# A change to a kernel

A Trainium2 kernel in Tile. Each change is traced through the code before it is run; then its result is given, and at the end why.

## The inputs

From the reference program:

~~~python
D_MODEL = 1024
BATCH = 1
SEQ = 1024
DEPTH = 1
CHUNK = 64
HEAD_DIM = 64
A_HEADS = 4
A_LEFT_CHUNKS = 8
A_MAX_REL = 128
B_HEADS = 4
C_HEADS = 4
IDX_HEADS = 4
IDX_DIM = 64
TOPK_MAX = 256
N_BRANCH = 3
MIX_W = 256
D_FF = 2816
CONV_W = 3
Q_BLOCK = 128
ROPE_THETA = 10000.0
EPS = 1e-6
NEG = -1e30
COL_SIZES = (MIX_W, MIX_W, MIX_W,
             MIX_W, MIX_W, MIX_W, B_HEADS,
             MIX_W, HEAD_DIM, HEAD_DIM,
             IDX_HEADS * IDX_DIM, IDX_DIM, IDX_HEADS,
             N_BRANCH * D_MODEL)
N_IN = sum(COL_SIZES)
kernel_name = "hybrid_streaming_encoder"
_drawn_inputs = setup_inputs
def setup_inputs(seed: int = 0) -> dict:
    key = jax.random.key(seed)
    ks = jax.random.split(key, 16)
    f32 = jnp.float32
    nrm = lambda k, shape, s: jax.random.normal(k, shape, f32) * s
    return {
        'x': nrm(ks[0], (BATCH, SEQ, D_MODEL), 1.0),
        'c': nrm(ks[1], (BATCH, D_MODEL), 1.0),
        'w_ada': nrm(ks[2], (DEPTH, D_MODEL, 6 * D_MODEL), D_MODEL ** -0.5),
        'b_ada': nrm(ks[3], (DEPTH, 6 * D_MODEL), 0.01),
        'norm_g': 1.0 + nrm(ks[4], (DEPTH, 4, D_MODEL), 0.05),
        'w_in': nrm(ks[5], (DEPTH, D_MODEL, N_IN), D_MODEL ** -0.5),
        'b_gate': nrm(ks[6], (DEPTH, N_BRANCH, D_MODEL), 0.01),
        'rel_table': nrm(ks[7], (DEPTH, A_HEADS, 2 * A_MAX_REL + 1), 0.2),
        'b_forget': jax.random.uniform(ks[8], (DEPTH, B_HEADS), f32, 1.0, 4.0),
        'w_branch': nrm(ks[9], (DEPTH, N_BRANCH, MIX_W, D_MODEL), MIX_W ** -0.5),
        'w_out': nrm(ks[10], (DEPTH, D_MODEL, D_MODEL), D_MODEL ** -0.5),
        'w_up': nrm(ks[11], (DEPTH, D_MODEL, 2 * D_FF), D_MODEL ** -0.5),
        'conv_w': nrm(ks[12], (DEPTH, CONV_W, D_FF), CONV_W ** -0.5),
        'conv_b': nrm(ks[13], (DEPTH, D_FF), 0.01),
        'w_down': nrm(ks[14], (DEPTH, D_FF, D_MODEL), D_FF ** -0.5),
    }
def setup_inputs(seed=0):
    import zlib
    import numpy as np
    out = dict(_drawn_inputs(seed))
    spreads = {}
    factors = {'b_ada': 2.851, 'b_gate': 28.165, 'rel_table': 4.098, 'conv_b': 8.0}
    for name, (base, spread) in spreads.items():
        noise = np.random.default_rng([zlib.crc32(name.encode()), seed]).standard_normal(out[name].shape)
        drawn = base * np.exp(spread * noise) if base else spread * noise
        out[name] = __import__('jax').numpy.asarray(drawn.astype(out[name].dtype))
    for name, factor in factors.items():
        out[name] = (out[name] * factor).astype(out[name].dtype)
    return out
~~~

## The kernel

This version passes the check below. Parts that the changes do not touch are left out, as marked.

~~~python
from contextlib import ExitStack
import concourse.bass as bass
import concourse.tile as tile
from concourse import mybir
from concourse._compat import with_exitstack
F32 = mybir.dt.float32
F32R = mybir.dt.float32r
BF = mybir.dt.bfloat16
I32 = mybir.dt.int32
AF = mybir.ActivationFunctionType
OP = mybir.AluOpType
PSUM = bass.MemoryType.PSUM
DRAM = bass.MemoryType.DRAM
P = 128
S = 1024
D = 1024
KD = D // P
NB = S // P
HALF = 512
DH = 64
NF = 2816 // P
N_IN = 5320
TOPK = 256
EPS = 1e-6
N_RAW, N_E, N_K4, N_B4, N_STK, N_PT, N_BI, N_P4 = 3, 5, 9, 7, 4, 2, 1, 12
AHEAD = 1
N_T2 = 3
PRIO_S = 0
N_LATE = 2
D_AHEAD = 2
D_LOAD = 2
YG_POOL = (2, 2, 2, 2, 2, 2, 2, 1)
D_POOL = (2, 4, 5)
PRIO_N = 60
N_BANKS = {"d": 2, "s": 3, "n": 3}
N_EARLY = 12
RATE_IDX = 0.3
PRIO = 0
FPRIO = 30
PULLS = (1, 0.7, 0.7, 1.25, 1.25, 0, 0)
RATES = (0.45,) * 6
NEG = -1e30
C_QA, C_KA, C_VA = 0, 256, 512
C_QB, C_KB, C_VB, C_FB = 768, 1024, 1280, 1536
C_QC, C_KC, C_VC = 1540, 1796, 1860
C_QI, C_KI, C_WI, C_ZG = 1924, 2180, 2244, 2248
@with_exitstack
def encoder_layer(ctx: ExitStack, tc: tile.TileContext, x, w_ada, w_in, w_branch, w_out, w_up, w_down,
                  vec_a, vec_c, rel_pad, b_forget, cos_t, sin_t, out, dbg=None):
    nc = tc.nc
    act = nc.scalar
    dve = nc.vector
    pool = nc.gpsimd
    pe = nc.tensor
    def dump(name, ap):
        if dbg and name in dbg:
            nc.sync.dma_start(dbg[name], ap)
    const = ctx.enter_context(tc.tile_pool(name="const", bufs=1))
    hp = ctx.enter_context(tc.tile_pool(name="hp", bufs=2))
    rawp = ctx.enter_context(tc.tile_pool(name="rawp", bufs=N_RAW))
    w4p = ctx.enter_context(tc.tile_pool(name="w4p", bufs=4))
    k4p = ctx.enter_context(tc.tile_pool(name="k4p", bufs=N_K4))
    small = ctx.enter_context(tc.tile_pool(name="small", bufs=4))
    psum = ctx.enter_context(tc.tile_pool(name="psum", bufs=2, space=PSUM))
    dram = ctx.enter_context(tc.tile_pool(name="dram", bufs=1, space=DRAM))
    x1_spill = dram.tile([S, D], F32, name="x1_spill")
    y_spill = dram.tile([3, 2, P, S], F32, name="y_spill")
    qc_spill = dram.tile([2, P, S], F32, name="qc_spill")
    M_spill = dram.tile([KD, P, 2, S], F32, name="M_spill")
    u_spill = dram.tile([NF, P, S], F32, name="u_spill")
    gate_spill = dram.tile([N_EARLY, P, S], F32, name="gate_spill")
    hh = hp.tile([P, KD, S], F32R, tag="h", name="hh")
    hl = hp.tile([P, KD, S], F32R, tag="h", name="hl")
    def raw4(name, shape=(P, 1024), dt=F32):
        return rawp.tile(list(shape), dt, tag="raw", name=name, bufs=N_RAW)
    def e4(name, shape=(P, 1024), dt=F32):
        return rawp.tile(list(shape), dt, tag="e", name=name, bufs=N_E)
    def k4(name, dt=F32, shape=(P, 1024)):
        return k4p.tile(list(shape), dt, tag="k4", name=name)
    def w4(name, shape):
        return w4p.tile(list(shape), F32R, tag="w4", name=name)
    def bank(tag, name):
        return psum.tile([P, HALF], F32, tag=tag, name=name, bufs=N_BANKS[tag])
    def sm(name, cols=1, dt=F32):
        return small.tile([P, cols], dt, tag=f"sm{cols}", name=name, bufs=40 if cols == 1 else 6)
    scp = ExitStack()
    sc_pool = scp.enter_context(tc.tile_pool(name="scores", bufs=1))
    bf_b = sc_pool.tile([P, 4], F32, name="bf_b")
    far = sc_pool.tile([P, 4], F32, name="far")
    boot = ExitStack()
    bootp = boot.enter_context(tc.tile_pool(name="boot", bufs=1))
    va = bootp.tile([112, P], F32, name="va")
    nc.sync.dma_start(va, vec_a)
    vc = bootp.tile([88, P], F32, name="vc")
    nc.sync.dma_start(vc, vec_c)
    dist = bootp.tile([P, P], I32, name="dist")
    pool.iota(dist, pattern=[[1, P]], base=0, channel_multiplier=-1)
    summ = bootp.tile([P, P], I32, name="summ")
    pool.iota(summ, pattern=[[1, P]], base=-(P - 1), channel_multiplier=1)
    ident = const.tile([P, P], F32, name="ident")
    dve.tensor_scalar(ident, dist, 0.0, None, op0=OP.is_equal)
    cmask = sc_pool.tile([P, 2 * P], F32, name="cmask")
    flip, upper = cmask[:, 0:P], cmask[:, P:]
    dve.tensor_scalar(flip, summ, 0.0, None, op0=OP.is_equal)
    dve.tensor_scalar(upper, dist, 0.0, None, op0=OP.is_ge)
    ident_r = sc_pool.tile([P, P], F32R, name="ident_r")
    dve.tensor_scalar(ident_r, dist, 0.0, None, op0=OP.is_equal)
    future = sc_pool.tile([P, P], F32R, name="future")
    dve.tensor_scalar(future, dist, 0.0, NEG, op0=OP.is_gt, op1=OP.mult)
    ones = sc_pool.tile([P, P], F32, name="ones")
    dve.memset(ones, 1.0)
    one = const.tile([P, 1], F32, name="one")
    dve.memset(one, 1.0)
    mhalf = const.tile([P, 1], F32, name="mhalf")
    dve.memset(mhalf, -0.5)
    cols = const.tile([P, 112], F32, name="cols")
    ccol = const.tile([P, 88], F32, name="ccol")
    pc = bank("n", "pc")
    pe.transpose(pc[:, 0:112], va, ident[0:112, 0:112])
    pe.transpose(pc[:, 128:216], vc, ident[0:88, 0:88])
    dve.tensor_copy(cols, pc[:, 0:112])
    dve.tensor_copy(ccol, pc[:, 128:216])
    boot.close()
    b_ada = cols[:, 0:48]
    norm_g = cols[:, 48:80]
    c_raw = cols[:, 80:88]
    gate_b = const.tile([P, 24], F32, name="gate_b")
    dve.tensor_scalar(gate_b, cols[:, 88:112], 0.5, None, op0=OP.mult)
    c_act = const.tile([P, KD], F32, name="c_act")
    act.activation(c_act, c_raw, AF.Tanh, scale=0.5)
    dve.scalar_tensor_tensor(c_act, c_act, 1.0, c_raw, op0=OP.add, op1=OP.mult)
    dve.tensor_scalar(c_act, c_act, 0.5, None, op0=OP.mult)
    mod = const.tile([P, 48], F32, name="mod")
    mod_b1 = const.tile([P, 48], F32, name="mod_b1")
    dve.tensor_copy(mod_b1, b_ada)
    for v in (1, 4):
        dve.tensor_scalar(mod_b1[:, v * 8:v * 8 + 8], b_ada[:, v * 8:v * 8 + 8], 1.0, None, op0=OP.add)
    mod_g = const.tile([P, 48], F32, name="mod_g")
    dve.memset(mod_g, 1.0)
    for v, g in ((1, 0), (2, 1), (4, 2), (5, 3)):
        dve.tensor_copy(mod_g[:, v * 8:v * 8 + 8], norm_g[:, g * 8:g * 8 + 8])
    def ada_load(srcs, alloc):
        wv = w_ada.rearrange("(k p) c -> p k c", p=P)
        raw = [alloc(f"ada_raw{g}", (P, 4, 2, P)) for g in range(2)]
        for g in range(2):
            ks_ = slice(4 * g, 4 * g + 4)
            if srcs[1] == srcs[0] + 1:
                nc.sync.dma_start(raw[g].rearrange("p k t c -> p k (t c)"), wv[:, ks_, srcs[0] * P:(srcs[0] + 2) * P])
            else:
                for j, u in enumerate(srcs):
                    nc.sync.dma_start(raw[g][:, :, j, :], wv[:, ks_, u * P:(u + 1) * P])
        return [raw[k // 4][:, k % 4] for k in range(KD)]
    def ada_steps(per_k):
        acc = small.tile([P, 2, 2, P], F32, tag="ada_acc", name="ada_acc", bufs=1)
        for k in range(KD):
            if k < 2:
                dve.tensor_scalar(acc[:, k], per_k[k], c_act[:, k:k + 1], None, op0=OP.mult)
            else:
                dve.scalar_tensor_tensor(acc[:, k % 2], per_k[k], c_act[:, k:k + 1], acc[:, k % 2],
                                         op0=OP.mult, op1=OP.add)
            yield acc
    def ada_end(srcs, acc):
        pm = bank("n", "ada_ps")
        for j, t in enumerate(srcs):
            for h in range(2):
                pe.matmul(pm[:, j:j + 1], acc[:, h, j], one, start=(h == 0), stop=(h == 1))
        for j, t in enumerate(srcs):
            last = dve.scalar_tensor_tensor(mod[:, t:t + 1], pm[:, j:j + 1], mod_b1[:, t:t + 1],
                                            mod_g[:, t:t + 1], op0=OP.add, op1=OP.mult)
        return last
    def ada_piece(srcs, per_k):
        for acc in ada_steps(per_k):
            pass
        ada_end(srcs, acc)
    def rstd_of(ss, name):
        v = sm(name)
        dve.tensor_scalar(v, ss, 1.0 / D, EPS, op0=OP.mult, op1=OP.add)
        r = sm(name + "r")
        pool.tensor_tensor(r, v, mhalf, op=OP.pow)
        return r
    def split(raw_ap, shape, name, eng=None, alloc=None):
        hi = (alloc or w4)(name + "h", shape)
        lo = (alloc or w4)(name + "l", shape)
        act.activation(hi, raw_ap, AF.Copy)
        (eng or dve).tensor_tensor(lo, raw_ap, hi.bitcast(F32), op=OP.subtract)
        return hi, lo
    def load_cols(w, c0, name, alloc=raw4, n=P):
        raw = alloc(name, (P, KD, P))
        nc.sync.dma_start(raw[:, :, 0:n], w[:, c0:c0 + n].rearrange("(k p) c -> p k c", p=P))
        return raw
    def mm_steps(o, wh, wl, hf):
        ts_ = slice(hf * HALF, (hf + 1) * HALF)
        for k in range(KD):
            if k:
                yield
            pe.matmul(o, wh[:, k], hh[:, k, ts_], start=(k == 0), stop=False)
            pe.matmul(o, wh[:, k], hl[:, k, ts_], start=False, stop=False)
            pe.matmul(o, wl[:, k], hh[:, k, ts_], start=False, stop=(k == KD - 1))
    def mm_feat(o, wh, wl, hf):
        for _ in mm_steps(o, wh, wl, hf):
            pass
    scores = {b: sc_pool.tile([P, P * (b + 1)], F32, name=f"sc{b}") for b in range(2, NB)}
    vC = sc_pool.tile([P, NB, DH], F32, name="vC")
    wi = sc_pool.tile([P, NB, 4], F32, name="wi")
    fb = sc_pool.tile([P, NB, 4], F32, name="fb")
    logf = sc_pool.tile([P, NB, 4], F32, name="logf")
    ab = sc_pool.tile([P, NB, 4], F32, name="ab")
# ... lines 208 to 210 left out
    b4p = p1.enter_context(tc.tile_pool(name="b4p", bufs=N_B4))
    def b4(name, shape=(P, 1024), dt=F32):
        return b4p.tile(list(shape), dt, tag="b4", name=name)
    def b4r(name, shape=(P, 1024)):
        return b4(name, shape, F32R)
# ... lines 216 to 218 left out
    for t in range(NB):
        xt = (e4 if t < N_E else k4 if t < 7 else b4)(f"x{t}")
        nc.sync.dma_start(xt, x[t * P:(t + 1) * P, :])
        xn.append(xt)
    raw_qi = [load_cols(w_in, C_QI + j * P, f"raw_qi{j}", raw4 if j else b4) for j in range(2)]
    ada_in[1] = ada_load((1, 9), raw4)
    raw_kk = b4("raw_kk", (P, KD, P))
    for o, cc, n in ((0, C_KC, 64), (64, C_KI, 64)):
# ... lines 227 to 230 left out
    for k in range(2, 4):
        ada_in[k] = ada_load((k, 8 + k), k4_any if k % 2 == 0 else raw4)
    g0 = []
    g0_ps = [[bank("d", "g0_0a"), bank("d", "g0_0b")], [bank("s", "g0_1a"), bank("s", "g0_1b")],
             [bank("s", "g0_2a"), bank("n", "g0_2b")]]
    h32 = {}
    def x_norm(t):
        ss = sm(f"ss{t}")
        act.activation(junk_a, xn[t], AF.Square, accum_out=ss)
        r = rstd_of(ss, f"r{t}")
        dve.tensor_scalar(xn[t], xn[t], r, None, op0=OP.mult)
    turned = {}
    def g0_turn(k, hf):
        pt = bank("n", f"xT{k}_{hf}")
        for t in range(4):
            pe.transpose(pt[:, t * P:(t + 1) * P], xn[hf * 4 + t][:, k * P:(k + 1) * P], ident)
        turned[k, hf] = pt
    def g0_hi(k, hf):
        if not hf:
            h32[k] = b4(f"h32_{k}")
        hs = slice(hf * HALF, (hf + 1) * HALF)
        act.activation(h32[k][:, hs], turned[k, hf], AF.Identity, bias=mod[:, k:k + 1], scale=mod[:, 8 + k:9 + k])
        act.activation(hh[:, k, hs], h32[k][:, hs], AF.Copy)
    def g0_lo(k, hf):
        hs = slice(hf * HALF, (hf + 1) * HALF)
        pool.tensor_tensor(hl[:, k, hs], h32[k][:, hs], hh[:, k, hs].bitcast(F32), op=OP.subtract)
    def g0_mm(k, m, lo):
        wh, wl = g0[m]
        for hf in range(2):
            ts_ = slice(hf * HALF, (hf + 1) * HALF)
            o = g0_ps[m][hf]
            if lo:
                pe.matmul(o, wh[:, k], hl[:, k, ts_], start=False, stop=(k == KD - 1))
            else:
                pe.matmul(o, wh[:, k], hh[:, k, ts_], start=(k == 0), stop=False)
                pe.matmul(o, wl[:, k], hh[:, k, ts_], start=False, stop=False)
    def wqi(j):
        g0.append(split(raw_qi[j], (P, KD, P), f"wqi{j}"))
    E = mybir.EngineType
    with tc.manual_schedule(engines={E.Activation, E.DVE, E.Pool, E.PE}):
        for acc in ada_steps(ada_in[0]):
            pass
# ... lines 273 to 285 left out
        for k in range(KD):
# ... lines 287 to 289 left out
            if k + 1 < KD:
# ... lines 291 to 296 left out
                else:
                    for acc in steps:
                        pass
                    g0.append(split(raw_kk, (P, KD, P), "wkk", alloc=lambda n, sh: k4(n, F32R, sh)))
                if k + 4 < KD:
                    ada_in[k + 4] = ada_load((k + 4, 12 + k), k4_any if k % 2 == 0 else raw4)
            else:
                for hf in range(2):
# ... lines 305 to 317 left out
    nc.sync.dma_start(sin, sin_t)
    raw_m = raw4("raw_m", (P, KD, P))
    for o, cc, n in ((0, C_VC, 64), (64, C_WI, 4), (68, C_FB, 4)):
        nc.sync.dma_start(raw_m[:, :, o:o + n], w_in[:, cc:cc + n].rearrange("(k p) c -> p k c", p=P))
    wm2 = split(raw_m[:, :, 0:72], (P, KD, 72), "wm2")
    dump("hh", hh.bitcast(F32))
    def rope(halves, name, scale, alloc):
        z = alloc("z_" + name)
        zs = b4("zs_" + name)
        for hf in range(2):
            act.activation(z[:, hf * HALF:(hf + 1) * HALF], halves[hf], AF.Copy, scale=scale)
        for q in range(4):
            nc.sync.dma_start(zs[q * 32:q * 32 + 32], z[(q ^ 1) * 32:(q ^ 1) * 32 + 32])
        dve.tensor_tensor(z, z, cos, op=OP.mult)
        pool.tensor_tensor(zs, zs, sin, op=OP.mult)
        dve.tensor_tensor(z, z, zs, op=OP.add)
        return z
    def stack_q(alloc, z, off, name, eng=None):
        q = alloc(name)
        own, oth = slice(off, off + 64), slice(64 - off, 128 - off)
        act.activation(q[own], z[own], AF.Copy)
        (eng or dve).tensor_tensor(q[oth], z[own], q[own].bitcast(F32), op=OP.subtract)
        return q
    def stack_k(alloc, z, off, name, eng=None):
        k1 = stack_q(alloc, z, off, name + "1", eng)
        k2 = alloc(name + "2")
        nc.sync.dma_start(k2[0:64].bitcast(F32), k1[64:128].bitcast(F32))
        nc.sync.dma_start(k2[64:128].bitcast(F32), k1[0:64].bitcast(F32))
        return k1, k2
    def qk(o, q, ks, qb, k0, n, masked=False):
        qs = q[:, qb * P:(qb + 1) * P]
        pe.matmul(o[:, 0:n], qs, ks[0][:, k0:k0 + n], start=True, stop=False)
        if masked:
            pe.matmul(o[:, n - P:n], ident_r, future, start=False, stop=False)
        pe.matmul(o[:, 0:n], qs, ks[1][:, k0:k0 + n], start=False, stop=True)
# ... lines 353 to 371 left out
    def v_weights(c0, name, alloc):
        ws = []
        for g in range(2):
            raw = raw4(f"raw_{name}{g}", (P, 4, 256))
            nc.sync.dma_start(raw, w_in[g * 512:(g + 1) * 512, c0:c0 + 256].rearrange("(k p) c -> p k c", p=P))
            ws.append(split(raw, (P, 4, 256), f"{name}{g}", pool, alloc))
        return ws
    def v_tiles(name):
        return [k4(f"{name}{g}", F32, (P, 4, 256)) for g in range(2)]
    def v_steps(ws, v, t, name):
        o = bank("d", f"{name}ps{t}")
        tk = slice(t * P, (t + 1) * P)
        for k in range(KD):
            if k and k % 2 == 0:
                yield
            hi, lo = ws[k // 4]
            pe.matmul(o[:, 0:256], hh[:, k, tk], hi[:, k % 4], start=(k == 0), stop=False)
            pe.matmul(o[:, 0:256], hh[:, k, tk], lo[:, k % 4], start=False, stop=False)
            pe.matmul(o[:, 0:256], hl[:, k, tk], hi[:, k % 4], start=False, stop=(k == KD - 1))
        act.activation(v[t // 4][:, t % 4], o[:, 0:256], AF.Copy)
        yield
    def m_tile(c0, name, evac):
        def prep():
            return split(load_cols(w_in, c0, "raw_" + name), (P, KD, P), "w" + name, pool)
        def steps(w):
            for hf in range(2):
                o = bank("d", f"{name}_{hf}")
                yield from mm_steps(o, w[0], w[1], hf)
                evac(o, hf)
                yield
        return prep, steps
    def z_tile(c0, name, scale, into, key):
        def evac(o, hf):
            if not hf:
                into[key] = k4("z_" + name)
            act.activation(into[key][:, hf * HALF:(hf + 1) * HALF], o, AF.Copy, scale=scale)
        return m_tile(c0, name, evac)
    def run_all(items, marks):
        w = items[0][0]()
        for n, (_, steps) in enumerate(items):
            w_next = items[n + 1][0]() if n + 1 < len(items) else None
            yield from steps(w)
            w = w_next
            marks.append(n)
    z_A, z_B, vA, vB, qc_parts = {}, {}, [], [], []
    def values(c0, name, into):
        def prep():
            return v_weights(c0, name, w4)
        def steps(ws):
            into.extend(v_tiles(name))
            for t in range(NB):
                yield from v_steps(ws, into, t, name)
        return prep, steps
    def gate(b, m, done):
        tg = []
        def evac(o, hf):
            if not hf:
                tg.append(k4(f"tg{b}_{m}"))
            act.activation(tg[0][:, hf * HALF:(hf + 1) * HALF], o, AF.Tanh, scale=0.5,
                           bias=gate_b[:, b * 8 + m:b * 8 + m + 1])
            if hf:
                done(tg[0])
        return m_tile(C_ZG + b * D + m * P, f"g{b}_{m}", evac)
    early = [i for i in range(3 * KD) if (i + 1) * N_EARLY // (3 * KD) > i * N_EARLY // (3 * KD)]
    def early_gate(i):
        return gate(early[i] // KD, early[i] % KD, lambda tg: nc.sync.dma_start(gate_spill[i], tg))
    def qc_tile(j):
        prep, steps = m_tile(C_QC + j * P, f"qc{j}", lambda o, hf: qc_parts.append(o))
        def with_rope(w):
            yield from steps(w)
            nc.sync.dma_start(qc_spill[j], rope(qc_parts[-2:], f"qc{j}", DH ** -0.5, b4))
        return prep, with_rope
    def z_AB(z, cq, ck, j, n):
        return [z_tile(cq + j * P, f"q{n}{j}", 1.0, z, f"q{j}"),
                z_tile(ck + j * P, f"k{n}{j}", DH ** -0.5, z, f"k{j}")]
# ... lines 447 to 455 left out
    def tick(n_tiles):
        fill["due"] += n_tiles * fill["rate"]
        while fill["due"] >= 1.0:
            fill["due"] -= 1.0
            with tc.high_priority(-FPRIO):
                next(fill["steps"], None)
    def drain(n_items):
        while len(marks) < n_items and next(fill["steps"], 0) != 0:
            pass
    k_idx = stack_k(b4r, z_kk, 64, "ki")
    def idx_q(h):
        return stack_q(b4r, z_qi[h // 2], (h % 2) * 64, f"qi{h}")
    q_next = idx_q(0)
    fill["rate"] = RATE_IDX
    for h in range(4):
        q_idx = q_next
        for b in range(NB - 1, 1, -1):
            n = P * (b + 1)
            w_h = wi[:, b, h:h + 1]
            for c0 in range(0, n, HALF):
# ... lines 476 to 481 left out
                else:
                    rl = e4(f"rl{b}_{h}", (P, HALF))
                    act.activation(rl[:, 0:w], o[:, 0:w], AF.Relu)
                    dve.scalar_tensor_tensor(sc_, rl[:, 0:w], w_h, sc_, op0=OP.mult, op1=OP.add)
# ... lines 486 to 499 left out
    TB = list(range(2, NB))
    on_act = {6, 4, 3}
    lim = sc_pool.tile([P, 6], F32, name="lim")
# ... lines 503 to 505 left out
    cnt = sc_pool.tile([P, 6], F32, name="cnt")
    hit = sc_pool.tile([P, 6], I32, name="hit")
    res = sc_pool.tile([P, 6], I32, name="res")
    thr = sc_pool.tile([P, 6], I32, name="thr")
    def count_below(j, b):
        n = P * (b + 1)
        t_f = thr.bitcast(F32)[:, j:j + 1]
        if b in on_act:
            act.activation(junk_a[:, 0:n], scores[b], AF.Sign, scale=-1.0, bias=t_f, accum_out=cnt[:, j:j + 1])
        else:
            dve.tensor_scalar(junk_d[:, 0:n], scores[b], t_f, None, op0=OP.is_lt, op1=OP.add,
                              accum_out=cnt[:, j:j + 1])
    def select_keys():
        sgn = sc_pool.tile([P, 6], F32, name="sgn")
# ... lines 520 to 535 left out
        below = sc_pool.tile([P, 6], F32, name="below")
        res_f = res.bitcast(F32)
        mag = sc_pool.tile([P, 6], F32, name="mag")
# ... lines 539 to 567 left out
    def pull(n=1.0):
        owed[0] += n
        while owed[0] >= 1.0:
            owed[0] -= 1.0
            next(background, None)
# ... lines 573 to 578 left out
    stk = p2.enter_context(tc.tile_pool(name="stk", bufs=N_STK))
    ptp = p2.enter_context(tc.tile_pool(name="ptp", bufs=N_PT))
    vhp = p2.enter_context(tc.tile_pool(name="vhp", bufs=1))
    bip = p2.enter_context(tc.tile_pool(name="bip", bufs=N_BI))
    def stk_t(n):
        return stk.tile([P, 1024], F32R, tag="stk", name=n)
    def bias_t(n):
        return bip.tile([P, 1024], F32, tag="bias", name=n)
# ... lines 587 to 590 left out
    cum = sc_pool.tile([P, NB, 4], F32, name="cum")
    tot = sc_pool.tile([P, NB, 4], F32, name="tot")
# ... lines 593 to 599 left out
    def soft(hd, g):
# ... lines 601 to 603 left out
        for i in blocks:
            j0 = hd["first"](i)
            n = P * (i + 1 - j0)
            e = e4(f"{name}e{i}")
            mx = None
            bias = hd["bias"](i, n)
# ... lines 610 to 631 left out
    def weigh(hd, g, probs):
# ... lines 633 to 635 left out
        for j in range(probs[blocks[0]][1], blocks[1] + 1):
            jobs.append((j, [u for u, i in enumerate(blocks) if probs[i][1] <= j <= i]))
        acc = bank("n", f"{name}y{g}")
        pairs = [jobs[a:a + 2] for a in range(0, len(jobs), 2)]
# ... lines 640 to 642 left out
        for a, pr in enumerate(pairs):
# ... lines 644 to 647 left out
            for j, qs in sorted(pr, key=lambda r: -len(r[1])):
                c0 = pos
                for u in qs:
                    e, j0 = probs[blocks[u]]
                    pe.transpose(pt[:, pos:pos + P], e[:, (j - j0) * P:(j - j0 + 1) * P], ident)
                    pos += P
                segs.append((j, qs, c0, pos))
            ph = ptp.tile([P, HALF], F32R, tag="ph", name=f"{name}ph{g}_{a}")
            pl = ptp.tile([P, HALF], F32R, tag="pl", name=f"{name}pl{g}_{a}")
# ... lines 657 to 667 left out
    def v_split(pieces, name):
        t = vhp.tile([P, NB, P], F32R, tag="vhl", name=name)
        for ap, b0 in pieces:
            nb = ap.shape[1]
            act.activation(t[:, b0:b0 + nb, 0:64], ap, AF.Copy)
            pool.tensor_tensor(t[:, b0:b0 + nb, 64:128], ap, t[:, b0:b0 + nb, 0:64].bitcast(F32), op=OP.subtract)
        return t
    def head_A(h):
        ba = bias_t(f"ba{h}")
        hk = raw4(f"hk{h}", (P, 2, P))
        rp = rel_pad[h]
        for d in range(2):
# ... lines 680 to 684 left out
        act.activation(ba[:, 3 * P:4 * P], pt[:, P:2 * P], AF.Copy)
        with tc.issue_after(start_end.ins):
            dve.tensor_copy(ba[:, 0:3 * P], far[:, h:h + 1].to_broadcast([P, 3 * P]))
        pool.memset(ba[0:64, 4 * P + 64:5 * P], NEG)
        pool.memset(ba[64:128, 0:64], NEG)
        off = (h % 2) * 64
        return dict(name=f"A{h}", off=off, causal=False, first=lambda i: max(0, i - 4),
                    bias=lambda i, n: ba[:, 5 * P - n:5 * P],
                    q=stack_q(stk_t, z_A[f"q{h // 2}"], off, f"Aq{h}", pool),
                    ks=stack_k(stk_t, z_A[f"k{h // 2}"], off, f"Ak{h}", pool),
                    v=lambda: v_split([(vA[g][:, :, h * 64:h * 64 + 64], g * 4) for g in range(2)], f"Av{h}"))
    def head_B(h):
# ... lines 697 to 702 left out
        off = (h % 2) * 64
        return dict(name=f"B{h}", off=off, causal=True, first=lambda i: 0,
                    bias=lambda i, n: nb_[:, 0:n],
                    q=stack_q(stk_t, z_B[f"q{h // 2}"], off, f"Bq{h}", pool),
                    ks=stack_k(stk_t, z_B[f"k{h // 2}"], off, f"Bk{h}", pool),
                    v=lambda: v_split([(vB[g][:, :, h * 64:h * 64 + 64], g * 4) for g in range(2)], f"Bv{h}"))
    C = {}
    def head_C(h):
# ... lines 711 to 718 left out
        def values():
            if h == 0:
                C["v"] = v_split([(vC[:, :, :], 0)], "Cv")
            return C["v"]
        return dict(name=f"C{h}", off=off, causal=False, first=lambda i: 0,
                    bias=lambda i, n: (cmask[:, P:], cmask)[i] if i < 2 else scores[i],
                    q=stack_q(stk_t, C["z"], off, f"Cq{h}", pool), ks=C["ks"], v=values)
# ... lines 726 to 728 left out
    def finish_one():
        hd, g, probs = pending.pop(0)
        with tc.high_priority(PRIO):
            weigh(hd, g, probs)
        if g == 3 and hd["off"]:
            nc.sync.dma_start(y_spill[hd["yi"][0], hd["yi"][1]], hd["y"])
    nxt = None
    y_cur = None
    for n_h, (f, h) in enumerate(heads):
# ... lines 738 to 743 left out
        for g in range(4):
            with tc.high_priority(PRIO):
                pending.append((hd, g, soft(hd, g)))
            if g == 3 and n_h + 1 < len(heads):
                drain(needs.get(heads[n_h + 1], 0))
# ... lines 749 to 760 left out
    def late_gate(b, m):
        got = []
        prep, steps = gate(b, m, got.append)
        for _ in steps(prep()):
            pass
        return got[0]
# ... lines 767 to 771 left out
    p4p = p3.enter_context(tc.tile_pool(name="p4p", bufs=N_P4))
    def p4(name, shape=(P, 1024), dt=F32):
        return p4p.tile(list(shape), dt, tag="p4", name=name)
    def p4r(name, shape=(P, 1024)):
        return p4(name, shape, F32R)
    ada_todo = [(a, a + 1) for v in (2, 3, 4) for a in range(v * 8, v * 8 + 8, 2)]
    ada_next = None
    M = [None] * KD
    for b in range(3):
        y_s = []
        for j in range(2):
            yt = k4(f"yb{b}_{j}")
            nc.sync.dma_start(yt, y_spill[b, j])
            y_s.append(split(yt, (P, S), f"y{b}_{j}", alloc=lambda n, sh: e4(n, sh, F32R)))
        for m in range(KD):
            wb = p4r(f"wb{b}_{m}", (P, 2, 2, P))
            rb = raw4(f"wbr{b}_{m}", (P, 2, P))
            nc.sync.dma_start(rb, w_branch[b][:, m * P:(m + 1) * P].rearrange("(k p) c -> p k c", p=P))
            act.activation(wb[:, 0], rb, AF.Copy)
            dve.tensor_tensor(wb[:, 1], rb, wb[:, 0].bitcast(F32), op=OP.subtract)
            if b * KD + m in early:
                tg = k4(f"tgb{b}_{m}")
                nc.sync.dma_start(tg, gate_spill[early.index(b * KD + m)])
            else:
                tg = tg_ahead.pop((b, m), None) or late_gate(b, m)
            if b == 0:
                M[m] = p4(f"M{m}")
            for hf in range(2):
                ts_ = slice(hf * HALF, (hf + 1) * HALF)
                oy = bank("s", f"yp{b}_{m}_{hf}")
                for j in range(2):
                    yhi, ylo = y_s[j]
                    pe.matmul(oy, wb[:, 0, j], yhi[:, ts_], start=(j == 0), stop=False)
                    pe.matmul(oy, wb[:, 0, j], ylo[:, ts_], start=False, stop=False)
                    pe.matmul(oy, wb[:, 1, j], yhi[:, ts_], start=False, stop=(j == 1))
                dst = M[m] if b == 0 else tg
                dve.scalar_tensor_tensor(dst[:, ts_], tg[:, ts_], 1.0, oy, op0=OP.add, op1=OP.mult)
            if b:
                pool.tensor_tensor(M[m], M[m], tg, op=OP.add)
            if b == 2:
                mh = k4(f"Mh{m}", F32R)
                act.activation(mh, M[m], AF.Copy, scale=0.5)
                dve.scalar_tensor_tensor(M[m].bitcast(F32R), M[m], 0.5, mh.bitcast(F32), op0=OP.mult, op1=OP.subtract)
                nc.sync.dma_start(M_spill[m][:, 0], mh.bitcast(F32))
                nc.sync.dma_start(M_spill[m][:, 1], M[m])
            if b or m:
                if ada_next is not None:
                    ada_piece(*ada_next)
                ada_next = None
                if ada_todo:
                    a = ada_todo.pop(0)
                    ada_next = (a, ada_load(a, k4_any))
    p3.close()
    opp = ctx.enter_context(tc.tile_pool(name="opp", bufs=3))
    def t2(name, shape=(P, HALF)):
        return opp.tile(list(shape), F32, tag="t2", name=name, bufs=N_T2)
    def mod_row(v, halves, banks=None):
        for g in range(2):
            o = banks[g] if banks else bank("s", f"row{v}_{g}")
            for k in range(4):
                c = v * 8 + g * 4 + k
                pe.transpose(o[:, k * P:(k + 1) * P], mod[:, c:c + 1].to_broadcast([P, P]), ident)
            act.activation(halves[g], o, AF.Copy)
    def proj_tokens(n_k, operand, w, blocks, banks, name, stagger, engs):
        tags = iter(banks)
        o = [[bank(next(tags), f"{name}o{t}{e}") for e in range(2)] for t in range(len(blocks))]
        ts_ = slice(blocks[0] * P, (blocks[-1] + 1) * P)
        ops = []
        for k in range(n_k):
            raw = raw4(f"{name}raw{k}", (P, D))
            nc.sync.dma_start(raw, w[k * P:(k + 1) * P, :])
            wh, wl = split(raw, (P, D), f"{name}w{k}", engs[k % len(engs)])
            s = operand(k, ts_)
            ops.append((s, wh, wl))
            if k < n_k - stagger:
                steps = [(k, t) for t in range(len(blocks))]
            elif k < n_k - 1:
                continue
            else:
                steps = [(kk, t) for t in range(len(blocks)) for kk in range(n_k - stagger, n_k)]
            for kk, t in steps:
                s_, wh_, wl_ = ops[kk]
                tk = slice(t * P, (t + 1) * P)
                for e in range(2):
                    es = slice(e * HALF, (e + 1) * HALF)
                    pe.matmul(o[t][e], s_[:, 0, tk], wh_[:, es], start=(kk == 0), stop=False)
                    pe.matmul(o[t][e], s_[:, 0, tk], wl_[:, es], start=False, stop=False)
                    pe.matmul(o[t][e], s_[:, 1, tk], wh_[:, es], start=False, stop=(kk == n_k - 1))
        return o
    def normed(o, g_row, x1, tmp, name):
        ss2 = sm(name + "ss2", 2)
        for e in range(2):
            act.activation(tmp[:, e * HALF:(e + 1) * HALF], o[e], AF.Square, accum_out=ss2[:, e:e + 1])
        ss = sm(name + "ss")
        dve.tensor_tensor(ss, ss2[:, 0:1], ss2[:, 1:2], op=OP.add)
        r = rstd_of(ss, name)
        for e in range(2):
            es = slice(e * HALF, (e + 1) * HALF)
            dve.scalar_tensor_tensor(tmp[:, es], o[e], r, g_row[:, es], op0=OP.mult, op1=OP.mult)
        dve.tensor_tensor(x1, x1, tmp, op=OP.add)
    G1 = k4("G1")
    mod_row(2, (G1[:, 0:HALF], G1[:, HALF:]))
    big = [hp.tile([P, 2, 2, 4, 4, P], F32R, tag="h", name=f"big{j}") for j in range(2)]
    left = {"A11": big[0][:, 0], "A12": big[0][:, 1], "A22": big[1][:, 0], "S1": big[1][:, 1]}
    for n in ("S2", "S4", "S3"):
        left[n] = opp.tile([P, 2, 4, 4, P], F32R, tag="left", name=f"left_{n}")
    def put_left(name, src, i, eng):
        t = left[name]
        act.activation(t[:, 0, i], src, AF.Copy)
        eng.tensor_tensor(t[:, 1, i], src, t[:, 0, i].bitcast(F32), op=OP.subtract)
    h_even = [None]
    def second_norm(x1, xn2, tb):
        ss = sm(f"s2_{tb}")
        act.activation(xn2, x1, AF.Square, accum_out=ss)
        r = rstd_of(ss, f"n2_{tb}")
        dve.tensor_scalar(xn2, x1, r, None, op0=OP.mult)
        h32 = k4(f"h2_{tb}", F32, (P, KD, P))
        for g in range(2):
            pt = bank("n", f"xT2_{tb}_{g}")
            for kk in range(4):
                k = g * 4 + kk
                pe.transpose(pt[:, kk * P:(kk + 1) * P], xn2[:, k * P:(k + 1) * P], ident)
            for kk in range(4):
                k = g * 4 + kk
                if kk % 2:
                    act.activation(h32[:, k], pt[:, kk * P:(kk + 1) * P], AF.Identity,
                                   bias=mod[:, 24 + k:25 + k], scale=mod[:, 32 + k:33 + k])
                else:
                    dve.tensor_scalar(h32[:, k], pt[:, kk * P:(kk + 1) * P], mod[:, 32 + k:33 + k],
                                      mod[:, 24 + k:25 + k], op0=OP.mult, op1=OP.add)
        i = tb // 2
        lo, hi = h32[:, 0:4], h32[:, 4:8]
        if tb % 2 == 0:
            h_even[0] = h32
            put_left("A11", lo, i, dve)
            put_left("A12", hi, i, pool)
            return
        even = h_even[0]
        s = {n: t2(f"{n}_{i}", (P, 4, P)) for n in ("S1", "S2", "S3", "S4")}
        dve.tensor_tensor(s["S1"], lo, hi, op=OP.add)
        pool.tensor_tensor(s["S3"], even[:, 0:4], lo, op=OP.subtract)
        put_left("A22", hi, i, pool)
        dve.tensor_tensor(s["S2"], s["S1"], even[:, 0:4], op=OP.subtract)
        put_left("S1", s["S1"], i, dve)
        dve.tensor_tensor(s["S4"], even[:, 4:8], s["S2"], op=OP.subtract)
        put_left("S2", s["S2"], i, dve)
        put_left("S4", s["S4"], i, dve)
        put_left("S3", s["S3"], i, pool)
    w0, w1, w2, cb = (ccol[:, a * NF:(a + 1) * NF] for a in range(4))
    k4_first = lambda n, shape, dt: k4(n, dt, shape)
    w4_first = lambda n, shape, dt: w4(n, shape)
    R0 = dict(B11=e4, B21=e4, T1=e4, T2=w4_first, B22=w4_first, T3=k4_first, T4=k4_first)
    def up_weights(f):
        wa = load_cols(w_up, f * P, f"ua{f}")
        wg = load_cols(w_up, NF * P + f * P, f"ug{f}")
        b11, b21, b12, b22 = wa[:, 0:4], wa[:, 4:8], wg[:, 0:4], wg[:, 4:8]
        ta = w4p.tile([P, 2, 4, P], F32, tag="w4", name=f"ta{f}")
        tb = w4p.tile([P, 2, 4, P], F32, tag="w4", name=f"tb{f}")
        T1, T2, T3, T4 = ta[:, 0], ta[:, 1], tb[:, 0], tb[:, 1]
        r = {}
        def put(name, src, eng):
            if f:
                t = k4(f"r{name}_{f}", F32R, (P, 2, 4, P))
            else:
                t = R0[name](f"r{name}_{f}", (P, 2, 4, P), F32R)
            act.activation(t[:, 0], src, AF.Copy)
            eng.tensor_tensor(t[:, 1], src, t[:, 0].bitcast(F32), op=OP.subtract)
            r[name] = t
        put("B11", b11, dve)
        pool.tensor_tensor(T1, b12, b11, op=OP.subtract)
        put("B21", b21, dve)
        pool.tensor_tensor(T2, b22, T1, op=OP.subtract)
        put("T1", T1, dve)
        put("T2", T2, dve)
        put("B22", b22, pool)
        pool.tensor_tensor(T3, b22, b12, op=OP.subtract)
        put("T3", T3, dve)
        pool.tensor_tensor(T4, b21, T2, op=OP.subtract)
        put("T4", T4, dve)
        return r
    def merged(k, ts_):
        n = ts_.stop - ts_.start
        s = e4(f"m{k}_{ts_.start}", (P, 2, HALF), F32R)
        nc.sync.dma_start(s[:, :, 0:n].bitcast(F32), M_spill[k][:, :, ts_])
        return s
    late = []
    for n_p, blocks in enumerate(((0, 1, 2), (3, 4, 5), (6, 7))):
        o3 = proj_tokens(KD, merged, w_out, blocks, "ddsssn", f"wo{n_p}", 2, (pool, dve))
        for args in late:
            second_norm(*args)
        late = []
        if n_p == 2:
            r_first = up_weights(0)
        for t, tb in enumerate(blocks):
            x1 = k4(f"x1_{tb}")
            nc.sync.dma_start(x1, x[tb * P:(tb + 1) * P, :])
            xn2 = k4(f"xn2_{tb}")
            with tc.high_priority(PRIO_N if n_p == 2 else 0):
                normed(o3[t], G1, x1, xn2, f"n1_{tb}")
            nc.sync.dma_start(x1_spill[tb * P:(tb + 1) * P, :], x1)
            late.append((x1, xn2, tb))
    for args in late:
        with tc.high_priority(PRIO_S):
            second_norm(*args)
    def product(o, l, r, first, last, c0, c1):
        oc = o[:, c0:c1].rearrange("p (i c) -> p i c", c=P)
        for k in range(4):
            lh, ll = (left[l][:, j, c0 // P:c1 // P, k] for j in range(2))
            pe.matmul(oc, r[:, 0, k], lh, start=(first and k == 0), stop=False, skip_group_check=True)
            pe.matmul(oc, r[:, 0, k], ll, start=False, stop=False, skip_group_check=True)
            pe.matmul(oc, r[:, 1, k], lh, start=False, stop=(last and k == 3), skip_group_check=True)
    def up_tile(f, r, parts):
        X, Y, V = bank("d", f"X{f}"), bank("s", f"Y{f}"), bank("n", f"V{f}")
        a, g = e4(f"a{f}"), e4(f"g{f}")
        for n_part, (c0, c1) in enumerate(parts):
            def view(t, odd):
                t = t.rearrange("p (i two c) -> p i two c", two=2, c=P)
                return t[:, c0 // P:c1 // P, odd]
            def ps(o):
                return o[:, c0:c1].rearrange("p (i c) -> p i c", c=P)
            p1, p5, u2 = (t2(f"{n}_{f}_{c0}") for n in ("p1", "p5", "u2"))
            product(X, "A11", r["B11"], True, True, c0, c1)
            act.activation(p1[:, c0:c1], X[:, c0:c1], AF.Copy)
            if n_part == 0:
                yield
            product(Y, "A12", r["B21"], True, True, c0, c1)
            dve.tensor_tensor(view(a, 0), ps(Y), ps(p1), op=OP.add)
            product(V, "S1", r["T1"], True, True, c0, c1)
            act.activation(p5[:, c0:c1], V[:, c0:c1], AF.Copy)
            product(X, "S2", r["T2"], False, True, c0, c1)
            act.activation(u2[:, c0:c1], X[:, c0:c1], AF.Copy)
            product(V, "S4", r["B22"], False, True, c0, c1)
            dve.tensor_tensor(view(g, 0), ps(V), ps(u2), op=OP.add)
            product(X, "S3", r["T3"], False, True, c0, c1)
            dve.tensor_tensor(view(g, 1), ps(X), ps(p5), op=OP.add)
            if n_part == len(parts) - 1:
                yield
            product(X, "A22", r["T4"], False, True, c0, c1)
            act.activation(view(a, 1), ps(X), AF.Copy)
        cv = e4(f"cv{f}")
        act.activation(cv, a, AF.Identity, bias=cb[:, f:f + 1], scale=w2[:, f:f + 1])
        dve.scalar_tensor_tensor(cv[:, 1:], a[:, 0:S - 1], w1[:, f:f + 1], cv[:, 1:], op0=OP.mult, op1=OP.add)
        dve.scalar_tensor_tensor(cv[:, 2:], a[:, 0:S - 2], w0[:, f:f + 1], cv[:, 2:], op0=OP.mult, op1=OP.add)
        act.activation(cv, cv, AF.Gelu_apprx_tanh)
        pool.tensor_tensor(cv, cv, g, op=OP.mult)
        nc.sync.dma_start(u_spill[f], cv)
    r = r_first
    before = None
    for f in range(NF):
        tile_ = up_tile(f, r, [(0, 3 * P), (3 * P, HALF)] if f == 0 else [(0, HALF)])
        next(tile_)
        if before is not None:
            for _ in before:
                pass
        if f + 1 < NF:
            r = up_weights(f + 1)
        next(tile_)
        before = tile_
        if f in (2, 4, 6, 8):
            ada_piece((38 + f, 39 + f), ada_load((38 + f, 39 + f), raw4))
    for _ in before:
        pass
    ring = hp.tile([P, KD, S], F32R, tag="h", name="ring")
    acc = hp.tile([P, NB, S], F32, tag="h", name="acc")
    a2_ring, s12, s34 = (opp.tile([P, 4, S], F32, tag="left", name=n) for n in ("a2_ring", "s12", "s34"))
    XB = [bank(t, f"X_{i}") for i, t in enumerate("ddss")]
    VB = [bank(t, f"V_{i}") for i, t in enumerate("snnn")]
    n_left = 0
    def left_slot():
        nonlocal n_left
        n_left += 1
        return ring[:, n_left % KD].rearrange("p (a b) -> p a b", a=2)
    def side(t, odd):
        return t.rearrange("p (i two c) -> p i two c", two=2, c=P)[:, :, odd]
    def left_split(src, eng):
        t = left_slot()
        hi, lo = (t[:, j].rearrange("p (i c) -> p i c", c=P) for j in range(2))
        act.activation(hi, src, AF.Copy)
        eng.tensor_tensor(lo, src, hi.bitcast(F32), op=OP.subtract)
        return t
    def right_split(src, eng, name, alloc=None):
        t = alloc(name, (P, 2, HALF)) if alloc else k4(name, F32R, (P, 2, HALF))
        act.activation(t[:, 0], src, AF.Copy)
        eng.tensor_tensor(t[:, 1], src, t[:, 0].bitcast(F32), op=OP.subtract)
        return t
    ORDER = (("A11", "B11"), ("A12", "B21"), ("S1", "T1"), ("S2", "T2"), ("S4", "B22"), ("S3", "T3"), ("A22", "T4"))
    def down_load(f, alloc_u, alloc_w):
        u = alloc_u(f"u{f}")
        nc.sync.dma_start(u, u_spill[f])
        w = alloc_w(f"wd{f}")
        nc.sync.dma_start(w, w_down[f * P:(f + 1) * P, :])
        return u, w
    w4_raw = lambda n: w4p.tile([P, S], F32, tag="w4", name=n)
    loaded = {}
    def chunk_load(c):
        for k in range(2):
            loaded[c, 0, k] = down_load(4 * c + k, e4 if c else (lambda n: a2_ring[:, k]), raw4)
        for k in range(2):
            loaded[c, 1, k] = down_load(4 * c + 2 + k, lambda n: a2_ring[:, (2 * c + 2 + k) % 4], w4_raw)
    def prepared(c):
        src = [{}, {}]
        for k in range(2):
            (u1, wa), (u2, wb) = loaded[c, 0, k], loaded[c, 1, k]
            src[k].update(A11=side(u1, 0), A21=side(u1, 1), A12=side(u2, 0), A22=side(u2, 1),
                          B11=wa[:, 0:HALF], B12=wa[:, HALF:], B21=wb[:, 0:HALF], B22=wb[:, HALF:])
        def total(k, t, j, name, a, b, op):
            o = t[:, j]
            if name[0] == "S":
                o = o.rearrange("p (i c) -> p i c", c=P)
            (pool if c else dve).tensor_tensor(o, src[k][a], src[k][b], op=op)
            src[k][name] = o
        tmp = [dict(S12=view2(s12[:, k]), T12=view2(s12[:, 2 + k]), S34=view2(s34[:, k]), T34=view2(s34[:, 2 + k]))
               for k in range(2)]
        for n, (l, r) in enumerate(ORDER):
            ops = []
            for k in range(2):
                if l == "S1":
                    total(k, tmp[k]["S12"], 0, "S1", "A21", "A22", OP.add)
                    total(k, tmp[k]["T12"], 0, "T1", "B12", "B11", OP.subtract)
                elif l == "S2":
                    total(k, tmp[k]["S12"], 1, "S2", "S1", "A11", OP.subtract)
                    total(k, tmp[k]["S34"], 1, "S3", "A11", "A21", OP.subtract)
                    total(k, tmp[k]["T12"], 1, "T2", "B22", "T1", OP.subtract)
                elif l == "S4":
                    total(k, tmp[k]["S34"], 0, "S4", "A12", "S2", OP.subtract)
                elif l == "S3":
                    total(k, tmp[k]["T34"], 0, "T3", "B22", "B12", OP.subtract)
                elif l == "A22":
                    total(k, tmp[k]["T34"], 1, "T4", "B21", "T2", OP.subtract)
                ops.append((left_split(src[k][l], dve),
                            right_split(src[k][r], pool if n in D_POOL else dve, f"{r}_{c}_{k}")))
            yield ops
    N_C = 5
    def view2(t):
        return t.rearrange("p (a b) -> p a b", a=2)
    def all_prepared():
        for c in range(N_C):
            yield from prepared(c)
    C = {n: [acc[:, 2 * i + o, e * HALF:(e + 1) * HALF] for i in range(4)]
         for n, o, e in (("C11", 0, 0), ("C12", 0, 1), ("C21", 1, 0), ("C22", 1, 1))}
    PLAN = ((XB, True, "C11"), (VB, True, "C11"), (VB, True, "C22"), (XB, False, "C12"), (VB, False, "C12"),
            (XB, False, "C22"), (XB, False, "C21"))
    fin = []
    def final_operands():
        for j, (u, w) in enumerate(last_in):
            fin.append(([left_split(side(u, 0), dve)],
                        [right_split(w[:, e * HALF:(e + 1) * HALF], dve, f"wl{j}_{e}",
                                     None if j else w4) for e in range(2)]))
        for j, (u, w) in enumerate(last_in):
            fin[j][0].append(left_split(side(u, 1), dve))
    def final_block(tb, banks):
        xr = (e4 if tb % 3 else raw4)(f"xf{tb}")
        nc.sync.dma_start(xr, x1_spill[tb * P:(tb + 1) * P, :])
        ss2 = sm(f"n3_{tb}ss2", 2)
        i, odd = tb // 2, tb % 2
        y, yg, sq = acc[:, tb], s34[:, i], s12[:, 1 + i % 3]
        for e in range(2):
            o = banks[e]
# ... lines 1130 to 1137 left out
            act.activation(sq[:, es], y[:, es], AF.Square, accum_out=ss2[:, e:e + 1])
            (pool if e < YG_POOL[tb] else dve).tensor_tensor(yg[:, es], y[:, es], G2[e], op=OP.mult)
        ss = sm(f"n3_{tb}ss")
        dve.tensor_tensor(ss, ss2[:, 0:1], ss2[:, 1:2], op=OP.add)
        r = rstd_of(ss, f"n3_{tb}")
        for e in range(2):
            es = slice(e * HALF, (e + 1) * HALF)
            dve.scalar_tensor_tensor(xr[:, es], yg[:, es], r, xr[:, es], op0=OP.mult, op1=OP.add)
            nc.sync.dma_start(out[tb * P:(tb + 1) * P, es], xr[:, es])
    chunk_load(0)
    preps = all_prepared()
# ... lines 1149 to 1151 left out
    for c in range(N_C):
        for n, (banks, starts, into) in enumerate(PLAN):
            if n == D_LOAD:
                if c + 1 < N_C:
                    chunk_load(c + 1)
                else:
                    last_in = [down_load(4 * N_C + j, e4, raw4) for j in range(2)]
            nxt_ = next(preps, None)
            if nxt_ is not None:
                ready.append(nxt_)
            ops = ready.pop(0)
            for i in range(4):
# ... lines 1164 to 1185 left out
def rope_tables():
    import numpy as np
    f32 = np.float32
    inv = np.power(f32(10000.0), -np.arange(0, DH, 2, dtype=f32) / f32(DH)).astype(f32)
    ang = (np.arange(S, dtype=f32)[:, None] * inv[None, :]).astype(f32)
    c, s = np.cos(ang).astype(f32).T, np.sin(ang).astype(f32).T
    return np.concatenate([c, c, c, c]).copy(), np.concatenate([-s, s, -s, s]).copy()
# ... lines 1193 to 1205 left out
def kernel(**inputs):
# ... lines 1207 to 1209 left out
    nc = bacc.Bacc("TRN2", target_bir_lowering=False, num_devices=1)
    arrays, args = {}, {}
    for name, a in host_arrays(inputs).items():
        arrays[f"in_{name}"] = np.ascontiguousarray(a)
        args[name] = nc.dram_tensor(f"in_{name}", a.shape, mybir.dt.from_np(a.dtype), kind="ExternalInput").ap()
    args["out"] = nc.dram_tensor("out_0", (S, D), F32, kind="ExternalOutput").ap()
    with tile.TileContext(nc) as tc:
        encoder_layer(tc, **args)
    r = run_bass_kernel_spmd(nc, [arrays], core_ids=[0])
    return r.results[0]["out_0"].reshape(1, S, D)
~~~

## The check

Each version is built for the chip and then run in the instruction-level simulator with its race detector on. The run must end, and the outputs must be finite and agree with the reference within bounds. A version can fail by a data race, a semaphore race, a deadlock, NaN or inf, wrong values, a read of memory that it has not written, or a refusal by the build. The simulator fills memory that was never written with NaN and refuses most reads of bytes that still belong to an earlier tile. Tile gives a tile its slot at its first write; tiles of one tag take their slots in the order in which the code first writes them, while other ready work may be reordered; a deadlock over slots is found when the kernel is built. The race detector takes semaphore waits and drains, with what follows from them, as order. Queue order serves between TensorE's matmuls and transposes, except in the row-tile case below; on another engine it does not order a compute instruction's write after an earlier compute instruction's read, whatever the distance. It also counts as data races, when nothing orders them, two engines on one PSUM bank and 32-partition quadrant, reads included; two matmuls from different row tiles of one tiling mode into one bank and quadrant; and two Pool instructions in which different Q7 cores both read or both write the same 16 partitions, the cores being counted from each operand's start partition. A wait on an engine's compute instruction covers its earlier compute instructions. Most reads of SBUF or PSUM bytes last written under another tensor's name are refused, padding included.

## Change 1, to the kernel above

~~~diff
--- before.py
+++ after.py
@@ -25,6 +25,8 @@
 N_RAW, N_E, N_K4, N_B4, N_STK, N_PT, N_BI, N_P4 = 3, 5, 9, 7, 4, 2, 1, 12
 AHEAD = 1
 N_T2 = 3
+N_FIRST = 2
+UP_POS = 3
 PRIO_S = 0
 N_LATE = 2
 D_AHEAD = 2
@@ -920,7 +922,7 @@
     w0, w1, w2, cb = (ccol[:, a * NF:(a + 1) * NF] for a in range(4))
     k4_first = lambda n, shape, dt: k4(n, dt, shape)
     w4_first = lambda n, shape, dt: w4(n, shape)
-    R0 = dict(B11=e4, B21=e4, T1=e4, T2=w4_first, B22=w4_first, T3=k4_first, T4=k4_first)
+    R0 = dict(B11=e4, B21=e4, T1=e4, T2=w4_first, B22=w4_first, T3=k4_first, T4=raw4)
     def up_weights(f):
         wa = load_cols(w_up, f * P, f"ua{f}")
         wg = load_cols(w_up, NF * P + f * P, f"ug{f}")
@@ -957,19 +959,24 @@
     late = []
     for n_p, blocks in enumerate(((0, 1, 2), (3, 4, 5), (6, 7))):
         o3 = proj_tokens(KD, merged, w_out, blocks, "ddsssn", f"wo{n_p}", 2, (pool, dve))
-        for args in late:
+        done = []
+        for args in late[:3 if n_p < 2 else N_FIRST]:
             second_norm(*args)
-        late = []
-        if n_p == 2:
+        if UP_POS == n_p == 2:
             r_first = up_weights(0)
         for t, tb in enumerate(blocks):
             x1 = k4(f"x1_{tb}")
             nc.sync.dma_start(x1, x[tb * P:(tb + 1) * P, :])
             xn2 = k4(f"xn2_{tb}")
-            with tc.high_priority(PRIO_N if n_p == 2 else 0):
-                normed(o3[t], G1, x1, xn2, f"n1_{tb}")
+            normed(o3[t], G1, x1, xn2, f"n1_{tb}")
             nc.sync.dma_start(x1_spill[tb * P:(tb + 1) * P, :], x1)
-            late.append((x1, xn2, tb))
+            done.append((x1, xn2, tb))
+        if n_p == 2:
+            for args in late[N_FIRST:]:
+                second_norm(*args)
+        late = done
+    if UP_POS == 3:
+        r_first = up_weights(0)
     for args in late:
         with tc.high_priority(PRIO_S):
             second_norm(*args)
~~~

### Trace

1. The diff, hunk by hunk.
- Hunk 1 adds `N_FIRST = 2` and `UP_POS = 3`.
- Hunk 2 moves `rT4_0`, shape (P, 2, 4, P) F32R, from tag "k4" (9 slots) to tag "raw" (`N_RAW` = 3).
- Hunk 3 delays `second_norm` of block 5 until after `normed` of blocks 6 and 7, drops the priority on `normed`, and moves `up_weights(0)` behind the loop. It touches tags k4, raw, w4, e, t2, left, h, sm1, sm2 and PSUM tags d, s, n.

2. Loop order after the change.
- n_p=0: proj(0,1,2), `late` empty, normed 0 to 2.
- n_p=1: proj(3,4,5), `late[:3]` gives second_norm 0, 1, 2, then normed 3 to 5.
- n_p=2: proj(6,7), `late[:2]` gives second_norm 3, 4, then normed 6, 7, then `late[2:]` gives second_norm 5.
- After the loop: `up_weights(0)`, second_norm 6, 7.

`UP_POS == n_p == 2` is false with 3, so `r_first` is set once, after the loop. Each block gets second_norm once, in the order 0 to 7. `h_even[0]` is set at block 4, used at 5, set at 6, used at 7, so the pairing and `i = tb // 2` are kept.

3. Size and legality of `rT4_0` in "raw". `raw4(name, shape, dt)` matches the call `R0[name](f"r{name}_{f}", (P, 2, 4, P), F32R)`. The tile holds 2·4·128·4 = 4096 bytes per partition, equal to the (P, KD, P) F32 tiles of that tag, so no space grows. `act.activation(t[:, 0], ...)` and `dve.tensor_tensor(t[:, 1], ...)` write both halves under its name before `product(X, "A22", r["T4"], ...)` reads them.

4. Tag "raw" inside `up_weights(0)`. First writes come in the order ua0, ug0, rT4_0. The three previous holders are `wo2raw5..7`, freed after their `split`. Does rT4_0 wait on something that waits on it? It takes the third slot while ua0 and ug0 are live; 3 of 3 are held, and the write proceeds. ua0 is last read by `pool.tensor_tensor(T4, b21, T2, ...)` and ug0 by `T3 = b22 - b12`, neither of which needs a raw slot.

5. Tag "raw" in the f loop. At f=0, `up_weights(1)` loads ua1 and ug1 into the two slots freed by ua0 and ug0, while rT4_0 holds the third. The last read of rT4_0 is the final `product(X, "A22", ...)` of part 1, coded during f=1 in `for _ in before`, ahead of `up_weights(2)`. Part 0's read is coded at the second `next(tile_)` of f=0. Those products need `left`, the banks X, Y, V and t2 slots, none of them raw. ua2 follows the release of ua1, ug1 or rT4_0. The first `ada_load(..., raw4)` is at f=2, when rT4_0 is gone, so that trip matches the earlier count.

6. Tag "k4" at n_p=2, the suspicion being a tenth live tile. On entry the live tiles are G1, x1_3, xn2_3, x1_4, xn2_4, x1_5, xn2_5 and h2_2 (kept as `even`): 8.
- second_norm 3 writes h2_3: at most 9. x1_3 is free even earlier, after `dve.tensor_scalar(xn2, x1, r, ...)` and its spill. Afterwards x1_3, xn2_3, h2_2 and h2_3 go: 5 remain.
- second_norm 4 writes h2_4 and frees x1_4 and xn2_4: G1, x1_5, xn2_5, h2_4 = 4.
- x1_6, xn2_6, x1_7, xn2_7 bring it to 8. G1 has its last printed read in normed 7: 7.
- second_norm 5 writes h2_5: 8. It then frees x1_5, xn2_5, h2_4 and h2_5: 4.
- `up_weights(0)` takes only rT3_0 from k4: 5. h2_6: 6, then 4; h2_7: 5, then 1.

The peak in code order is at most 9 of 9, on the trip of block 3, which the change does not alter. An early DMA of x1_6 or x1_7 cannot take a slot ahead of h2_3 or h2_4, because first writes of one tag follow code order.

7. Tag "k4" into the f loop. rT3_0 is held, and `up_weights(1)` adds seven tiles: 8 of 9, one fewer than before. At f=1, `up_weights(2)` comes after tile 0 is finished, and by the first yield tile 1 has read rB11_1: 6 remain. Three new tiles fit, and further ones wait on products of tile 1 coded after the second `next`. Those products depend on no new k4 tile, and this stretch is unchanged apart from rT4_0 leaving the tag.

8. PSUM at n_p=2. With two blocks, `tags = iter("ddsssn")` gives d, d, s, s, so no "n" bank is held by `o3`. `xT2_{tb}_{g}` of blocks 3, 4 and 5 rotate through 3 "n" slots, each released by its four evacuations. At n_p=1 block 5's second half takes one "n" slot; normed 5 releases it before proj(6,7). Banks X0, Y0, V0 are first written after normed 6 and 7 free d and s. Do two engines meet on a bank? `normed` has ScalarE and VectorE reading `o[e]`, and `second_norm` alternates them on `pt`. The Trainium skill, page PSUM — Partial Sum Buffer, counts two readers on one bank and quadrant as a collision. Tile serializes any same-bank pair of engines within a tensor, which closes it in the new order too.

9. Tags "w4" and "e". The w4 order is `wo2w*` pairs, ta0, tb0 and rT2_0, rB22_0. By first write it is ta0, rT2_0, rB22_0, tb0: 4 of 4, after the proj(6,7) matmuls release theirs. At f=0, ta1 takes the slot of ta0 or tb0, both freed inside `up_weights(0)`. Tag "e" has `m{k}` tiles freed by proj, then rB11_0, rB21_0, rT1_0, then a0 and g0: 5 of 5. `normed` and `second_norm` use neither tag, so moving `up_weights(0)` behind the loop leaves these sequences as they were.

10. Tag "t2" in second_norm 5: four tiles on 3 slots. First writes are S1, S3, S2, then S4. S4 needs a slot; S1 is released after `S2 = S1 - even` and `put_left("S1", ...)`, both coded before `s["S4"]` is written. No t2 tile of `up_tile` is written before block 7's.

11. Reads of `left`. Part (0, 384) of tile 0 reads i = 0..2, written by blocks 0 to 5; part (384, 512) reads i = 3, written by blocks 6 and 7. All these writes are coded before the f loop, so Tile records them as read-after-write dependencies.

12. The removed `tc.high_priority(PRIO_N ...)` carried no wait. The change adds no instruction; it shifts neighbours only. In-place chains such as `xn2` written by ScalarE and then VectorE, and `x1` read by the spill DMA, stay under tile dependencies. The Pool `pow` in `rstd_of` works on whole 128-partition tiles starting at partition 0, so each core stays on its own partitions. The left-out parts of `final_block` are not touched by the diff.

13. Weighing. Values are unchanged, and up to `up_weights(1)` the slot counts traced above fit in code order: k4 peaks at no more than 9 of 9, raw at 3 of 3, w4 at 4 of 4. The riskiest new access is rT4_0 holding a raw slot through tile 0. It is closed by `for _ in before: pass`, which codes its last read before `up_weights(2)` and before any `ada_load`. A scheduling deadlock from the tight tags is the remaining possible fault, with no cycle traced. The forecast is a pass.

Verdict before the run: it passes the check (chance of passing: 80 in 100).

### Result

The version passed the check.

## Why change 1 passed

A near version deadlocked:

~~~text
DeadlockException: Deadlock detected!
Tile x1_4_8532 (needed by I-8533, InstDMACopy from kernel.py::963) is waiting for a slot of tag 'k4' of pool 'k4p' (bufs=9); all of that tag's slots are held by G1_8022, x1_0_8254, x1_1_8270, x1_2_8286, x1_3_8516, xn2_0_8256, xn2_1_8272, xn2_2_8288, xn2_3_8518.
Tile wo2o10_8670 (needed by I-8686, InstMatmult from kernel.py::857) is waiting for a slot of tag 's' of pool 'psum' (bufs=3); all of that tag's slots are held by wo1o10_8304, wo1o11_8305, wo1o20_8306.
[cut]
~~~

From that version to this one:

~~~diff
--- before.py
+++ after.py
@@ -26,4 +26,6 @@
 AHEAD = 1
 N_T2 = 3
+N_FIRST = 2
+UP_POS = 3
 PRIO_S = 0
 N_LATE = 2
@@ -921,5 +923,5 @@
     k4_first = lambda n, shape, dt: k4(n, dt, shape)
     w4_first = lambda n, shape, dt: w4(n, shape)
-    R0 = dict(B11=e4, B21=e4, T1=e4, T2=w4_first, B22=w4_first, T3=k4_first, T4=k4_first)
+    R0 = dict(B11=e4, B21=e4, T1=e4, T2=w4_first, B22=w4_first, T3=k4_first, T4=raw4)
     def up_weights(f):
         wa = load_cols(w_up, f * P, f"ua{f}")
@@ -959,4 +961,8 @@
         o3 = proj_tokens(KD, merged, w_out, blocks, "ddsssn", f"wo{n_p}", 2, (pool, dve))
         done = []
+        for args in late[:3 if n_p < 2 else N_FIRST]:
+            second_norm(*args)
+        if UP_POS == n_p == 2:
+            r_first = up_weights(0)
         for t, tb in enumerate(blocks):
             x1 = k4(f"x1_{tb}")
@@ -966,8 +972,10 @@
             nc.sync.dma_start(x1_spill[tb * P:(tb + 1) * P, :], x1)
             done.append((x1, xn2, tb))
-        for args in late:
-            second_norm(*args)
+        if n_p == 2:
+            for args in late[N_FIRST:]:
+                second_norm(*args)
         late = done
-    r_first = up_weights(0)
+    if UP_POS == 3:
+        r_first = up_weights(0)
     for args in late:
         with tc.high_priority(PRIO_S):
~~~

The tight place is tag "k4", with `N_K4` = 9 slots, in the loop over block groups. The rule comes from the check's description and the message: a tile takes its slot at its first write, tiles of one tag are first written in code order, and a tenth tile waits for a release; the build reports a deadlock when every release depends on work that must follow that tile.

The line that keeps the count right is `for args in late[:3 if n_p < 2 else N_FIRST]: second_norm(*args)`, coded ahead of the new `x1` loads. At n_p=1 it releases x1_0 to x1_2 and xn2_0 to xn2_2 first: G1, six tiles, h2_0 and h2_1 make at most 9.

The near version codes `second_norm` after the block loop. G1, three pairs, x1_3 and xn2_3 make 1 + 6 + 2 = 9, exactly the holders the message lists, and x1_4 waits. The old pairs are freed by `second_norm`. Its opening Square first writes `ss` of tag "sm1", which must follow the `ss` of `normed` 4 and so x1_4 and xn2_4; its `h32 = k4(...)` must follow x1_4 too. The waiting wo2o10 is a consequence: the three "s" banks of wo1 belong to blocks 4 and 5, whose `normed` cannot run.

Deferring only block 5 fits: G1, x1_5, xn2_5, h2_4 and two new pairs make 8, and h2_5 makes at most 9. The kernel before the change also had `second_norm` ahead of the loads.

The trace in hindsight. Step 6 decided it by counting "k4" at n_p=2; step 2 fixed the order. Step 6 did not count n_p=1, where the near version stuck.

Step 6 is right at "h2_2 (kept as `even`): 8". Block 2's call is coded at n_p=1, so h2_2 is live: G1, six tiles and h2_2 do make 8, and that count stands. Step 5 is right at "when rT4_0 is gone": at f=2 it is gone. Step 4 overcounts at "while ua0 and ug0 are live": the first write of rT4_0 reads T4, whose computation is the last read of ua0, so ua0 is already done; the conclusion that the write proceeds stands.

Apart from that overcount, no step is shown false.

Only the release of G1 in step 6 rested on left-out lines, which that step marks with "last printed read". The result settles the doubt of step 13: the build found no slot deadlock on k4, raw or w4. It settles nothing about the chip.

To carry over. When a change moves a consumer later in a loop, count the live tiles of each tag in code order on every trip, including tiles the moved consumer itself allocates from the same tag, and compare the peak with the tag's slot count.
